# A change to a kernel

A Trainium2 kernel in raw Bass. Each change is traced through the code before it is run; then its result is given, and at the end why.

## The inputs

From the reference program:

~~~python
D_MODEL = 1024
BATCH = 1
SEQ = 512
DEPTH = 2
N_EVEN = (DEPTH + 1) // 2
N_ODD = DEPTH // 2
F32 = jnp.float32
NORM_EPS = 1e-6
D_FF = 2816
CONV_WIDTH = 4
LRU_WIDTH = D_MODEL // 2
LRU_BLOCKS = 8
LRU_BLOCK = LRU_WIDTH // LRU_BLOCKS
LRU_C = 8.0
RWKV_WIDTH = D_MODEL // 2
RWKV_HEADS = 8
RWKV_HEAD_DIM = RWKV_WIDTH // RWKV_HEADS
DECAY_RANK = 64
ICLR_RANK = 64
GATE_RANK = 128
RWKV_GN_EPS = 64e-5
SHIFT_WIDTH = 3 * RWKV_WIDTH + DECAY_RANK + ICLR_RANK + GATE_RANK
AB_IN = 2 * LRU_WIDTH + SHIFT_WIDTH
AB_MIX = LRU_WIDTH + RWKV_WIDTH
DN_HEADS = 8
DN_HEAD_DIM = 128
DN_WIDTH = DN_HEADS * DN_HEAD_DIM
DN_CHUNK = 64
C_IN = 4 * DN_WIDTH + 2 * DN_HEADS
kernel_name = 'hybrid_rglru_rwkv7_gdn_macaron'
~~~

The reference program's inputs, by name, type and shape:

~~~text
x: float32 [1, 512, 1024]
ffn_norm: float32 [2, 2, 1024]
ffn_w_gate: float32 [2, 2, 1024, 2816]
ffn_w_up: float32 [2, 2, 1024, 2816]
ffn_w_down: float32 [2, 2, 2816, 1024]
mix_norm: float32 [2, 1024]
final_norm: float32 [1024]
ab_w_in: float32 [1, 1024, 2816]
lru_conv_w: float32 [1, 4, 512]
lru_conv_b: float32 [1, 512]
lru_gate_a_w: float32 [1, 8, 64, 64]
lru_gate_a_b: float32 [1, 512]
lru_gate_x_w: float32 [1, 8, 64, 64]
lru_gate_x_b: float32 [1, 512]
lru_a_param: float32 [1, 512]
rwkv_mu: float32 [1, 1792]
rwkv_w0: float32 [1, 512]
rwkv_w2: float32 [1, 64, 512]
rwkv_a0: float32 [1, 512]
rwkv_a2: float32 [1, 64, 512]
rwkv_g2: float32 [1, 128, 512]
rwkv_k_k: float32 [1, 512]
rwkv_k_a: float32 [1, 512]
rwkv_r_k: float32 [1, 8, 64]
rwkv_ln_w: float32 [1, 512]
rwkv_ln_b: float32 [1, 512]
ab_w_out: float32 [1, 1024, 1024]
c_w_in: float32 [1, 1024, 4112]
dn_conv_w: float32 [1, 4, 3072]
dn_A_log: float32 [1, 8]
dn_dt_bias: float32 [1, 8]
dn_norm: float32 [1, 128]
c_w_out: float32 [1, 1024, 1024]
~~~

## The kernel

This version passes the check below. Parts that the changes do not touch are left out, as marked.

~~~python
from contextlib import ExitStack, contextmanager
import concourse.bass as bass
import numpy as np
from concourse import mybir
ALU = mybir.AluOpType
ACT = mybir.ActivationFunctionType
F32 = mybir.dt.float32
F32R = mybir.dt.float32r
P = 128
SEQ = 512
D_MODEL = 1024
D_FF = 2816
# ... lines 13 to 15 left out
AB_BLOCKS = 22
C_BLOCKS = 32
AB_ORDER = [*range(8), 20, 21, *range(12, 20), *range(8, 12)]
C_ORDER = [b + h for p in range(4) for b in (8, 0, 16) for h in (2 * p, 2 * p + 1)] + list(range(24, 32))
CHUNK = 64
NCHUNK = SEQ // CHUNK
TT = SEQ // P
HEADS = 8
# ... lines 24 to 26 left out
EPS = 1e-6
# ... lines 28 to 43 left out
def constants():
    s, t = np.meshgrid(np.arange(P), np.arange(P), indexing="ij")
    same = s // CHUNK == t // CHUNK
    mats = [s == t, s == s, same]
    pairs = [(s // (2 * m) == t // (2 * m)) & (s // m % 2 == 0) & (t // m % 2 == 1) for m in (1, 2, 4, 8, 16, 32)]
    halves = [m[:, :CHUNK] + m[:, CHUNK:] for m in (s == t, same & (s <= t), same & (s < t), *pairs)]
# ... lines 50 to 55 left out
        self.eng, self.sem, self.base, self.n = eng, sem, 0, 0
# ... lines 57 to 61 left out
    def link(self, ins):
        self.inc(ins)
        self.wait()
class Again:
    def __init__(self, name, sem, base):
        self.name, self.sem, self.base = name, sem, base
    def __call__(self, n):
        return self.sem, self.base + n
def layout(inputs):
    v = {k: np.asarray(a) for k, a in inputs.items()}
    def cols(a):
        return a.reshape(-1, P).transpose(1, 0)
    def blocks(w):
# ... lines 75 to 106 left out
def hybrid_trunk_kernel(nc, x, params, const, w_gate, w_up, w_down, ab_in, ab_out, lru_a, lru_x,
                        rwkv_wa, rwkv_g, c_in, c_tail, c_out, out, plan=("ffn0", "ab", "ffn1", "ffn2", "c", "ffn3")):
    units, base = [], {}
    for phase in plan:
# ... lines 111 to 117 left out
        else:
            first, last, count = (ab_in, ab_out, AB_BLOCKS) if phase == "ab" else (c_in, c_out, C_BLOCKS)
            units += [(first[b], KB * P) for b in range(count)]
# ... lines 121 to 132 left out
    with ExitStack() as ctx:
        arena_words = 53180
        ctx.enter_context(nc.sbuf_tensor("arena", [P, arena_words], F32))
# ... lines 136 to 143 left out
        ACT_AT = H_AT + 2 * KB * SEQ
# ... lines 145 to 164 left out
        def con(name):
            i = CONSTS.index(name) * P
            return CST[:, i:i + P]
        def half(name):
            i = len(CONSTS) * P + HALVES.index(name) * CHUNK
            return CST[:, i:i + CHUNK].unsqueeze(1).to_broadcast([P, NCHUNK, CHUNK])
# ... lines 171 to 177 stand in the diff
        landed = sem("constants_landed")
        x_landed = [sem(f"x_landed{i}") for i in range(KB // 2)]
        w_landed = [sem(f"weights_landed{s}") for s in range(RING)]
        hi_ready = sem("weights_hi_ready")
# ... lines 182 to 193 left out
        block = ctx.enter_context(nc.Block())
# ... lines 195 to 213 left out
        XTF = quad("XTF", ACT_AT + 5 * Q)
# ... lines 215 to 220 left out
        INV = [{k: at(f"{k}{b}", RAW_AT + (5 * b + n) * SEQ, [P, NCHUNK, CHUNK]) for n, k in enumerate(("TT", "TM", "XX", "XT", "IU"))}
# ... lines 222 to 238 left out
        lru_sq, lru_u2, lru_root, ya_ready, ya_hi, ya_lo, ya_kept = (sem("lru_sq"), sem("lru_u2"), sem("lru_root"),
                                                            sem("ya_ready"), sem("ya_hi"), sem("ya_lo"), sem("ya_kept"))
# ... lines 241 to 249 left out
        predict_mm, predict_added, solve_mm, solve_read, state_mm, state_ready = (sem("predict_mm"), sem("predict_added"), sem("solve_mm"), sem("solve_read"),
                                                    sem("state_mm"), sem("state_ready"))
# ... lines 252 to 257 left out
        def c_unit(name, k, n=TT):
            return at(name, ACT_AT + k * UW_, [P, n, P])
        O = at("O", ACT_AT, [P, HEADS, SEQ])
# ... lines 261 to 264 left out
        CS = []
        for s in range(2):
            k = 20 + 10 * s
            CS.append({
                "DT": c_unit(f"c_DT{s}", k), "ATT": c_unit(f"c_ATT{s}", k + 1),
                "OTOK": c_unit(f"c_OTOK{s}", k + 1),
                "TT": c_unit(f"c_TT{s}", k + 2),
                "UW": at(f"c_UW{s}", ACT_AT + (k + 2) * UW_, [P, TT, 2 * P]),
                "NS": c_unit(f"c_NS{s}", (35, 34)[s], 3),
                "MT": c_unit(f"c_MT{s}", k + 6, 2),
                "RHS": at(f"c_RHS{s}", ACT_AT + (k + 7) * UW_, [P, TT, 2 * P]),
                "KDT": c_unit(f"c_KDT{s}", k + 9),
            })
        def both(name, k):
            return at(name, ACT_AT + k * UW_, [P, NCHUNK, CHUNK])
# ... lines 280 to 285 stand in the diff
        GATE_C = at("GATE_C", TMP_AT, [P, 4, SEQ])
        CT = at("CT", SPARE_AT, [P, KB, 2 * HEADS])
        CTS = at("CTS", SPARE_AT + P, [P, 2, KB, 2 * HEADS], F32R)
        TL = at("TL", SPARE_AT + 3 * P, [P, 20, TT, HEADS])
        SC = at("SC", SPARE_AT, [P, 10, 2, TT])
        TANH = at("TANH", ACC_AT, [P, SEQ])
        TF = at("TF", TMP_AT + 3 * SEQ, [P, SEQ])
        BETA, GSUM = TL[:, 0], TL[:, 17]
        EG, KDEC, CD = TL[:, 4], TL[:, 5], TL[:, 6]
        KSS, LNK, SQK, OSS, OV, RN = (SC[:, k] for k in range(6))
# ... lines 296 to 317 left out
        c_kn, c_qn, c_sqk, c_ov, c_rn = (again(k) for k in ("c_kn", "c_qn", "c_sqk", "c_ov", "c_rn"))
        c_kk_mm, c_row_mm, c_dd, c_dexp, c_erow, c_tt, c_qk_mm, c_att, c_qe = (again(k) for k in (
            "c_kk_mm", "c_row_mm", "c_dd", "c_dexp", "c_erow", "c_tt", "c_qk_mm", "c_att", "c_qe"))
        c_ktr_mm, c_vtr_mm, c_ktok, c_vtok, c_ke, c_kdt, c_v = (again(k) for k in (
            "c_ktr_mm", "c_vtr_mm", "c_ktok", "c_vtok", "c_ke", "c_kdt", "c_v"))
        c_tm, c_xt1, c_x1, c_u_mm, c_iu, c_xx_mm, c_xx, c_xt, c_xt32_mm, c_xt32 = (again(k) for k in (
            "c_tm", "c_xt1", "c_x1", "c_u_mm", "c_iu", "c_xx_mm", "c_xx", "c_xt", "c_xt32_mm", "c_xt32"))
        c_tth, c_xtf_zero = again("c_tth"), again("c_xtf_zero")
        c_u21_mm, c_u21, c_xt64_mm, c_xt64, c_solve_mm, c_uw = (again(k) for k in (
            "c_u21_mm", "c_u21", "c_xt64_mm", "c_xt64", "c_solve_mm", "c_uw"))
        c_mt_mm, c_mt, c_n_mm, c_n, c_qw_mm, c_qw, c_scan_mm, c_state = (again(k) for k in (
            "c_mt_mm", "c_mt", "c_n_mm", "c_n", "c_qw_mm", "c_qw", "c_scan_mm", "c_state"))
        c_out_mm, c_osq, c_otok, c_ot_mm, c_o = (again(k) for k in ("c_out_mm", "c_osq", "c_otok", "c_ot_mm", "c_o"))
        def halves(ap):
            return ap.rearrange("p (t c) -> p t c", c=CHUNK)
        def token_cols(column):
            return column.unsqueeze(2).to_broadcast([P, TT, P])
# ... lines 335 to 338 left out
        def flat(t):
            return t[:, :, :].rearrange("p a b -> p (a b)")
# ... lines 341 to 347 left out
        def _(sp):
            def load(u, slot, src, cols):
                if fits(u - RING + 1):
                    sp.wait_ge(lo_ready, u - RING + 1)
                sp.dma_start(RAW[:, slot, 0:cols], src).then_inc(w_landed[slot], 16)
# ... lines 353 to 358 left out
            for phase in plan:
# ... lines 360 to 373 left out
                else:
                    count = AB_BLOCKS if phase == "ab" else C_BLOCKS
                    for j in range(0 if u0 else 1, count + KB):
                        if phase == "ab" and j == RING:
                            sp.wait_ge(unit_done, u0)
                            for half in range(2):
                                rows = slice(half * CHUNK, (half + 1) * CHUNK)
# ... lines 381 to 397 left out
        def _(pe):
            def unit(bank, c, i, src, rows, first, last, norm=None, ready=None, at_col=0, done=True):
                s = c % SPLIT
                pe.wait_ge(lo_ready, c + 4 * i + 1)
                for j, r in enumerate(rows):
                    cols = slice((at_col + j) * P, (at_col + j + 1) * P)
# ... lines 404 to 451 left out
            def pe_inverse_level(q, l, masked, gy):
# ... lines 453 to 463 left out
                for z in range(2):
# ... lines 465 to 469 left out
                    for r, blk in chunk_blocks():
                        cols = slice(blk * CHUNK, (blk + 1) * CHUNK)
# ... lines 472 to 483 left out
            for phase in plan:
# ... lines 485 to 499 left out
                if phase == "ab":
                    n, u0 = norm_of[phase], base[phase]
                    for t in range(AB_BLOCKS):
# ... lines 503 to 516 left out
                        if t >= AB_BLOCKS - 2:
                            k = t - (AB_BLOCKS - 2)
                            rows = slice(k * CHUNK, (k + 1) * CHUNK)
# ... lines 520 to 532 left out
                    for k, (src, need) in enumerate(((VF, 0), (KH, 3), (PINV, 6))):
# ... lines 534 to 538 left out
                        for j in range(TT):
# ... lines 540 to 543 left out
                            bank = BANK[(4 * k + j) % 2]
                            for r, c in chunk_blocks():
                                cc = slice(c * CHUNK, (c + 1) * CHUNK)
                                tr = pe.matmul(bank[r, cc], src[r, j, cc], con("ident")[r, r], start=True, stop=True)
# ... lines 548 to 578 left out
                    heads_of = [(b, slice(h * CHUNK, (h + 1) * CHUNK)) for b in range(4) for h in range(2)]
# ... lines 580 to 589 left out
                    for c in range(NCHUNK):
# ... lines 591 to 613 left out
                        if c < NCHUNK - 1:
                            for b, r in heads_of:
# ... lines 616 to 619 left out
                    for b in range(4):
                        pe.wait_ge(out_read, b + 1)
                        pe.matmul(BANK[b][:, :], con("ones_half"), YF[:, b, :], start=True, stop=True).then_inc(mean_mm, 1)
                    for b in range(4):
                        pe.wait_ge(out_sq_ready, b + 1)
                        pe.wait_ge(dev_ready, b + 1)
                        pe.matmul(BANK[4 + b][:, :], con("ones_half"), TMPQ[:, b, :], start=True, stop=True).then_inc(out_sq_mm, 1)
# ... lines 627 to 636 left out
                if phase == "c":
                    n, u0 = norm_of[phase], base[phase]
                    dense = iter(range(4 * C_BLOCKS))
                    def slot():
# ... lines 641 to 643 left out
                        unit(BANK[t % 2], u0 + t, 0, H_PARTS, (2 * k, 2 * k + 1), k == 0, k == 3, norm=n if t == 0 else None,
                             at_col=2 * k, done=k == 3)
# ... lines 646 to 653 left out
                    def tail_token_major():
                        pe.wait_ge(*tf_ready(1))
                        for j in range(TT):
                            tr = pe.transpose(BANK[7][:, j * 16:(j + 1) * 16], TF[0:2 * HEADS, j * P:(j + 1) * P],
                                              con("ident")[0:2 * HEADS, 0:2 * HEADS])
                        tr.then_inc(c_tail_mm.sem, 1)
                    def decay_sums():
                        pe.wait_ge(*c_decay(1))
                        flat_g = TL[:, 3].rearrange("p t h -> p (t h)")
                        pe.matmul(BANK[7][:, 128:160], con("causal"), flat_g, start=True, stop=True)
                        pe.matmul(BANK[7][:, 192:224], con("ones"), flat_g, start=True, stop=True).then_inc(gcum_mm.sem, 1)
# ... lines 665 to 675 stand in the diff
                        if p:
                            pe.wait_ge(*c_qw(2 * p - 1))
                        for s in range(2):
                            pe.wait_ge(*c_qsq(2 * p + s + 1))
                            for j in range(TT):
                                k = 4 * s + j
                                mm = pe.matmul(banks(0)[1][:, k:k + 1], QSQ[s][:, j * P:(j + 1) * P], con("ones")[:, 0:1],
                                               start=True, stop=True)
# ... lines 684 to 695 stand in the diff
                        cols = [slice(j * P, (j + 1) * P) for j in range(TT)]
                        for s in range(2):
                            b0, b1, b2 = banks(s)
                            pe.wait_ge(*c_silu(6 * p + s + 1))
                            pe.wait_ge(*c_qn(p + 1))
                            for c in cols:
# ... lines 702 to 704 left out
                        for s in range(2):
                            b0, b1, b2 = banks(s)
# ... lines 707 to 709 left out
                            for j, c in enumerate(cols):
                                mm = pe.matmul(b2[:, c], GSUM[:, j, h:h + 1].to_broadcast([P, P]), con("ident"), start=True, stop=True)
# ... lines 712 to 714 left out
                        for s in range(2):
                            b0, b1, b2 = banks(s)
                            pe.wait_ge(*c_dd(2 * p + s + 1))
                            pe.wait_ge(*c_erow(2 * p + s + 1))
                            for c in cols:
                                tr = pe.transpose(b2[:, c], K[s][:, c], con("ident"))
                            tr.then_inc(c_ktr_mm.sem, 1)
                        slot()
                        slot()
                        slot()
                        def query_products():
# ... lines 726 to 731 stand in the diff
                                mm.then_inc(c_qk_mm.sem, 1)
                        def values_turned():
                            for s in range(2):
                                b2 = banks(s)[2]
                                pe.wait_ge(*c_att(2 * p + s + 1))
                                pe.wait_ge(*c_silu(6 * p + 4 + s + 1))
# ... lines 738 to 752 stand in the diff
                                heads_back(p - 1)
                            if l == 1:
                                query_products()
# ... lines 756 to 778 stand in the diff
                            key_norms(p + 1)
                        slot()
# ... lines 781 to 788 stand in the diff
                        for s in range(2):
# ... lines 790 to 797 stand in the diff
                                if j % 2:
                                    mm.then_inc(c_solve_mm.sem, 1)
                        slot()
                        slot()
                        for s in range(2):
# ... lines 803 to 808 stand in the diff
                            mm.then_inc(c_mt_mm.sem, 1)
                            for j in range(3):
                                mm = pe.matmul(b0[:, cols[j]], CS[s]["KDT"][:, j, :], CS[s]["UW"][:, j, 0:P], start=True, stop=True)
                            mm.then_inc(c_n_mm.sem, 1)
                            for j in (1, 2, 3):
                                mm = pe.matmul(b1[:, cols[j - 1]], w[:, j, :], CS[s]["ATT"][:, j, :], start=True, stop=True)
                            mm.then_inc(c_qw_mm.sem, 1)
                        slot()
                        for k in range(2):
                            for s in range(2):
                                b0, b1, b2 = banks(s)
# ... lines 820 to 824 left out
                                pe.matmul(b2[:, cols[2 + k]], CS[s]["MT"][:, k, :], CS[s]["NS"][:, k, :],
                                          start=True, stop=True).then_inc(c_scan_mm.sem, 1)
                            slot()
                        for s in range(2):
                            b0, b1, b2 = banks(s)
                            pe.wait_ge(*c_state(4 * p + 2 + s + 1))
                            pe.wait_ge(*c_qw(2 * p + s + 1))
                            for j, c in enumerate(cols):
                                mm = pe.matmul(b0[:, c], CS[s]["ATT"][:, j, :], CS[s]["UW"][:, j, 0:P], start=True, stop=j == 0)
                                if j:
                                    mm = pe.matmul(b0[:, c], QQ[s][:, c], CS[s]["NS"][:, j - 1, :], start=False, stop=True)
# ... lines 836 to 856 left out
                    def mixed_rows(m, rows):
                        if m < 2 and rows[0] == 0:
# ... lines 859 to 872 left out
        def _(act):
            def split_hi(c, i):
                cols = units[c][1]
# ... lines 876 to 878 left out
                act.activation(WS[:, 0, c % SPLIT, 0:cols], RAW[:, c % RING, 0:cols], ACT.Copy).then_inc(hi_ready, 1)
# ... lines 880 to 904 left out
            def act_inverse(q):
                for l in range(5):
                    for z in range(2):
                        act.wait_ge(xx_mm[z], 5 * q + l + 1)
                        dst, bank = (INV[z]["XX"][:, :, :], BANK[4 * z]) if l < 4 else (XTF[:, 2 * q + z, :].rearrange("p (t c) -> p t c", c=CHUNK), BANK[4 * z + 1])
# ... lines 910 to 920 left out
            for phase in plan:
# ... lines 922 to 959 left out
                if phase == "ab":
# ... lines 961 to 1029 left out
                    for c in range(NCHUNK):
                        act.wait_ge(solve_mm, c + 1)
                        act.activation(GT[:, :, c * CHUNK:(c + 1) * CHUNK], BANK[2][:, 0:4 * CHUNK].rearrange("p (b v) -> p b v", v=CHUNK),
                                       ACT.Copy).then_inc(solve_read, 1)
                    act.wait_ge(out_mm, 4)
                    split_hi(u0 + AB_BLOCKS, 0)
                    act.activation(MIX_HI[:, 0:4, :], YA[:, :, :], ACT.Copy).then_inc(ya_hi, 1)
# ... lines 1037 to 1044 left out
                    act.activation(TMPQ[:, :, :], TMPQ[:, :, :], ACT.Exp, scale=-0.5).then_inc(decay_ready, 1)
                    for b in range(4):
                        act.wait_ge(mixed_ready, b + 1)
                        act.activation(MIX_HI[:, 4 + b, :], YF[:, b, :], ACT.Copy).then_inc(mixed_hi, 1)
                if phase == "c":
# ... lines 1050 to 1053 left out
                    def piece():
# ... lines 1055 to 1058 left out
                        if k == 1 and 0 <= t < 24:
# ... lines 1060 to 1063 left out
                            act.activation(c_place(t)[:, :], PAD[:, t % 2, 3:3 + SEQ], ACT.Copy,
                                           scale=par("dn_conv_w", 72 + C_ORDER[t])).then_inc(c_tap.sem, 1)
                        u = t - 1
                        if k == 2 and 0 <= u < C_BLOCKS:
# ... lines 1068 to 1070 left out
                            act.activation(TANH[:, :], c_place(u)[:, :] if u < 24 else c_place(u), ACT.Tanh,
                                           scale=0.5).then_inc(c_tanh.sem, 1)
                        v = t - 2
                        if k == 3 and 0 <= v < 24 and v % 6 < 4:
# ... lines 1075 to 1078 left out
                            act.activation((KSQ, QSQ)[kind][s][:, :], c_place(v)[:, :], ACT.Square).then_inc((c_ksq, c_qsq)[kind].sem, 1)
# ... lines 1080 to 1084 left out
                    def mixed_hi_copy(h):
                        act.wait_ge(*c_gated(h + 1))
                        act.activation(C_HI[:, h, :], O[:, h, :], ACT.Copy).then_inc(c_hi.sem, 1)
                    lo, hi = slice(0, CHUNK), slice(CHUNK, P)
                    def roots(p):
                        if p < 4:
                            act.wait_ge(*c_kn(p + 1))
                            step.inc(act.activation(LNK, KSS, ACT.Ln))
# ... lines 1093 to 1096 left out
                        if p < 4:
                            act.activation(SQK, LNK, ACT.Exp, scale=0.5, bias=float(np.log(0.5))).then_inc(c_sqk.sem, 1)
                        if p:
                            act.activation(RN, RN, ACT.Exp, scale=-0.5).then_inc(c_rn.sem, 1)
# ... lines 1101 to 1107 stand in the diff
                        roots(p)
                        piece()
                        for s in range(2):
                            b0, b1, b2 = banks(s)
                            act.wait_ge(*c_dd(2 * p + s + 1))
                            act.activation(CS[s]["DT"][:, :, :], CS[s]["DT"][:, :, :], ACT.Exp).then_inc(c_dexp.sem, 1)
                            act.activation(O[:, 2 * p + s, :], b2[:, :], ACT.Exp).then_inc(c_erow.sem, 1)
                        piece()
                        for s in range(2):
                            act.wait_ge(*c_tt(2 * p + s + 1))
                            for r in (lo, hi):
                                act.activation(C_TTH[r, TT * s:TT * (s + 1), :], CS[s]["TT"][r, :, r], ACT.Copy).then_inc(c_tth.sem, 1)
                        piece()
                        for s in range(2):
                            b0, b1, b2 = banks(s)
                            act.wait_ge(*c_ktr_mm(2 * p + s + 1))
                            act.activation(CS[s]["KDT"][:, :, :], quarters(b2[:, :]), ACT.Copy).then_inc(c_ktok.sem, 1)
# ... lines 1125 to 1131 stand in the diff
                                for s in range(2):
# ... lines 1133 to 1152 stand in the diff
                            for k in range(2):
                                act.wait_ge(*c_solve_mm(4 * p + 2 * s + k + 1))
                                for j in (2 * k, 2 * k + 1):
                                    ins = act.activation(CS[s]["UW"][:, j, :], (b0, b1)[k][:, j % 2 * 2 * P:(j % 2 + 1) * 2 * P],
                                                         ACT.Copy, scale=BR2[p % 2][:, s, j:j + 1])
                                ins.then_inc(c_uw.sem, 1)
# ... lines 1159 to 1161 left out
                        for s in range(2):
                            b0, b1, b2 = banks(s)
                            act.wait_ge(*c_n_mm(2 * p + s + 1))
                            act.activation(CS[s]["NS"][:, :, :], b0[:, 0:3 * P].rearrange("p (t c) -> p t c", t=3),
                                           ACT.Copy).then_inc(c_n.sem, 1)
# ... lines 1167 to 1169 left out
                        for s in range(2):
                            b0, b1, b2 = banks(s)
                            act.wait_ge(*c_out_mm(2 * p + s + 1))
                            for j in range(TT):
                                ins = act.activation(OSQ[s][:, j, :], b0[:, j * P:(j + 1) * P], ACT.Square,
                                                     accum_out=OSS[:, s, j:j + 1])
                            ins.then_inc(c_osq.sem, 1)
                        piece()
                    act.wait_ge(*c_tail_landed(16))
                    act.activation(CTS[:, 0, :, :], CT[:, :, :], ACT.Copy).then_inc(c_tail_hi.sem, 1)
                    for g in range(32):
                        piece()
                        if g == 18:
                            act.wait_ge(*tail_scaled(2))
                            step.link(act.activation(TL[:, 5], TL[:, 4], ACT.Abs))
                            act.activation(TL[:, 6], TL[:, 5], ACT.Exp, scale=-1.0).then_inc(al_act.sem, 1)
# ... lines 1186 to 1211 left out
        def _(pool):
            def residual(n, i, j):
# ... lines 1214 to 1218 left out
                pool.tensor_tensor(ACC[:, :], ACC[:, :], US[:, j, :], ALU.add).then_inc(acc_ready[j], 1)
# ... lines 1220 to 1290 left out
        def _(vec):
            def split_lo(c, i):
                cols = units[c][1]
# ... lines 1294 to 1361 left out
            for phase in plan:
# ... lines 1363 to 1590 left out
                if phase == "c":
# ... lines 1592 to 1597 left out
                    vec.tensor_tensor(CTS[:, 1, :, :], CT[:, :, :], CTS[:, 0, :, :].bitcast(F32), ALU.subtract).then_inc(c_tail_lo.sem, 1)
                    def tail():
# ... lines 1600 to 1605 left out
                        vec.tensor_tensor(TL[:, 4], TL[:, 11], PRM[:, db:db + HEADS].unsqueeze(1).to_broadcast([P, TT, HEADS]),
                                          ALU.add).then_inc(tail_scaled.sem, 1)
# ... lines 1608 to 1620 left out
                        step.link(vec.tensor_tensor(TL[:, 15], TL[:, 15], TL[:, 16], ALU.add))
                        vec.wait_ge(*al_act(2))
                        vec.scalar_tensor_tensor(TL[:, 3], TL[:, 15], -1.0, TL[:, 9, 0:1, :].to_broadcast([P, TT, HEADS]),
                                                 ALU.mult, ALU.mult).then_inc(c_decay.sem, 1)
                    pieces = iter(range(4 * C_BLOCKS + 8))
                    def gate(h):
                        vec.wait_ge(*c_silu(24 + h + 1))
                        vec.wait_ge(*c_o(h + 1))
                        vec.scalar_tensor_tensor(O[:, h, :], O[:, h, :], 0.5, GATE_C[:, h % 4, :], ALU.mult, ALU.mult).then_inc(c_gated.sem, 1)
                    def mixed_rest(h):
                        vec.wait_ge(*c_hi(h + 1))
                        vec.tensor_tensor(C_LO[:, h, :], O[:, h, :], C_HI[:, h, :].bitcast(F32), ALU.subtract).then_inc(c_lo.sem, 1)
                    def piece():
# ... lines 1634 to 1645 left out
                        if k == 2 and dst is not None:
                            vec.wait_ge(*c_z(t + 1))
                            vec.wait_ge(*c_tap(t + 1))
                            for r in (2, 1):
                                step.wait()
                                step.inc(vec.scalar_tensor_tensor(dst[:, :], pad[:, r:r + SEQ], par("dn_conv_w", 24 * r + C_ORDER[t]),
                                                                  dst[:, :], ALU.mult, ALU.add))
                        if k == 2 and 0 <= t - 26 < 6:
                            gate(t - 26)
                        if k == 3 and dst is not None:
                            step.wait()
                            vec.scalar_tensor_tensor(dst[:, :], pad[:, 0:SEQ], par("dn_conv_w", C_ORDER[t]), dst[:, :],
                                                     ALU.mult, ALU.add).then_inc(c_conv.sem, 1)
                        u = t - 1
                        if k == 3 and 0 <= u < C_BLOCKS:
                            x_ = KQV[u // 6 % 2][u % 6 // 2][u % 2][:, :] if u < 24 else GATE_C[:, u % 4, :]
                            vec.wait_ge(*c_tanh(u + 1))
                            vec.scalar_tensor_tensor(x_, TANH[:, :], 1.0, x_, ALU.add, ALU.mult).then_inc(c_silu.sem, 1)
                    def banks(s):
                        return BANK[2 + 3 * s:5 + 3 * s]
                    def key_norms(p):
# ... lines 1667 to 1673 stand in the diff
                                          ALU.mult).then_inc(c_kn.sem, 1)
                    def heads_of(bank):
                        return bank[:, 0:2 * TT].rearrange("p (s t) -> p s t", s=2)
                    def query_norms(p):
                        vec.wait_ge(*c_qn_mm(2 * p + 2))
                        vec.tensor_scalar(QN[p % 2], heads_of(banks(0)[1]), 4 * EPS, P * EPS, ALU.add, ALU.mult).then_inc(c_qn.sem, 1)
                    def out_sums(p):
# ... lines 1681 to 1684 left out
                        vec.wait_ge(*c_qn(p + 1))
                        vec.scalar_tensor_tensor(OV, OSS, 1.0 / P, QN[p % 2], ALU.mult, ALU.add).then_inc(c_ov.sem, 1)
                    def heads_scaled(p):
                        vec.wait_ge(*c_rn(p + 1))
# ... lines 1689 to 1694 stand in the diff
                        K, QQ, V = KQV[p % 2]
                        cols = [slice(j * P, (j + 1) * P) for j in range(TT)]
                        if p:
                            out_sums(p - 1)
                        piece()
                        for s in range(2):
                            b0, b1, b2 = banks(s)
                            h = 2 * p + s
                            vec.wait_ge(*c_row_mm(2 * p + s + 1))
                            for j, c in enumerate(cols):
                                ins = vec.scalar_tensor_tensor(CS[s]["DT"][:, j, :], b2[:, c], GSUM[:, j, h:h + 1], con("future"),
                                                               ALU.subtract, ALU.min)
                            ins.then_inc(c_dd.sem, 1)
                        vec.wait_ge(*c_kn(p + 1))
                        for s in range(2):
                            b0, b1, b2 = banks(s)
                            vec.wait_ge(*c_dexp(2 * p + s + 1))
                            vec.wait_ge(*c_kk_mm(2 * p + s + 1))
                            for j, c in enumerate(cols):
                                ins = vec.scalar_tensor_tensor(CS[s]["TT"][:, j, :], b1[:, c], BR2[p % 2][:, s, j:j + 1],
                                                               CS[s]["DT"][:, j, :], ALU.mult, ALU.mult)
                            ins.then_inc(c_tt.sem, 1)
# ... lines 1717 to 1719 left out
                        vec.tensor_tensor(C_XT[:, :, :], half("ident"), C_TM[:, :, :], ALU.subtract).then_inc(c_xt1.sem, 1)
                        vec.wait_ge(*c_xt1(p + 1))
                        turn(C_XX, C_XT).then_inc(c_x1.sem, 1)
# ... lines 1723 to 1727 left out
                        def query_decays():
                            for s in range(2):
# ... lines 1730 to 1732 left out
                                vec.tensor_tensor(CS[s]["ATT"][:, :, :], quarters(banks(s)[2][:, :]), CS[s]["DT"][:, :, :],
                                                  ALU.mult).then_inc(c_att.sem, 1)
                        def query_scaled(s):
                            vec.wait_ge(*c_erow(2 * p + s + 1))
                            vec.wait_ge(*c_qsq(2 * p + s + 1))
                            vec.tensor_tensor(QQ[s][:, :], QQ[s][:, :], O[:, 2 * p + s, :], ALU.mult).then_inc(c_qe.sem, 1)
# ... lines 1739 to 1751 stand in the diff
                        if p < 3:
                            key_norms(p + 1)
                        piece()
# ... lines 1755 to 1757 left out
                        for s in range(2):
                            b0, b1, b2 = banks(s)
                            h = 2 * p + s
                            vec.wait_ge(*c_mt_mm(2 * p + s + 1))
                            for k in range(2):
                                ins = vec.scalar_tensor_tensor(CS[s]["MT"][:, k, :], con("ident"), CD[:, k + 1, h:h + 1], b2[:, cols[k]],
                                                               ALU.mult, ALU.subtract)
                            ins.then_inc(c_mt.sem, 1)
                            vec.wait_ge(*c_qw_mm(2 * p + s + 1))
                            vec.wait_ge(*c_qe(2 * p + s + 1))
                            vec.tensor_tensor(QQ[s][:, P:SEQ], QQ[s][:, P:SEQ], b1[:, 0:3 * P], ALU.subtract).then_inc(c_qw.sem, 1)
                        piece()
                        for k in range(2):
                            for s in range(2):
                                b0, b1, b2 = banks(s)
                                vec.wait_ge(*c_n(2 * p + s + 1))
                                vec.wait_ge(*c_scan_mm(4 * p + 2 * k + s + 1))
                                vec.tensor_tensor(CS[s]["NS"][:, k + 1, :], CS[s]["NS"][:, k + 1, :], b2[:, cols[2 + k]],
                                                  ALU.add).then_inc(c_state.sem, 1)
# ... lines 1777 to 1780 left out
                    for g in range(32):
# ... lines 1782 to 1788 left out
                        if g == 29:
                            vec.wait_ge(*gcum_mm(1))
                            vec.tensor_copy(GSUM, BANK[7][:, 128:160].rearrange("p (t h) -> p t h", t=TT)).then_inc(gtok_ready.sem, 1)
                            vec.tensor_copy(TL[:, 19], BANK[7][:, 192:224].rearrange("p (t h) -> p t h", t=TT)).then_inc(gtok_ready.sem, 1)
                            vec.wait_ge(*gtok_ready(2))
                            vec.tensor_tensor(TL[:, 18], TL[:, 19], GSUM, ALU.subtract).then_inc(gtok_ready.sem, 1)
# ... lines 1795 to 1841 left out
~~~

## The check

Each version is built for the chip and then run in the instruction-level simulator with its race detector on. The run must end, and the outputs must be finite and agree with the reference within bounds. A version can fail by a data race, a semaphore race, a deadlock, NaN or inf, wrong values, a read of memory that it has not written, or a refusal by the build. The simulator fills memory that was never written with NaN and refuses most reads of bytes that still belong to an earlier tile.

## Change 1, to the kernel above

~~~diff
--- before.py
+++ after.py
@@ -171,7 +171,8 @@
         def par(name, i=0):
             c = PARAMS[name][0] + i
             return PRM[:, c:c + 1]
-        BANK = [ctx.enter_context(nc.psum_tensor(f"bank{i}", [P, SEQ], F32)) for i in range(8)]
+        PS = ctx.enter_context(nc.psum_tensor("banks", [P, 8, SEQ], F32))
+        BANK = [PS[:, i, :] for i in range(8)]
         GATE, UP, DOWN, SQ = BANK[0:2], BANK[2:4], BANK[4:6], BANK[6]
         def sem(name):
             return ctx.enter_context(nc.semaphore(name))
@@ -280,6 +281,17 @@
         C_TM, C_XT, C_IU, C_U21, C_TTH, C_XX = (both("c_TM", 23), both("c_XT", 33), both("c_IU", 26), both("c_U21", 26),
                                                 both("c_TTH", 34), both("c_XX", 35))
         XTF_C = at("c_XTF", ACT_AT + 24 * UW_, [P, 2 * TT, P])
+        HALF_BANK = TT * CHUNK
+        def two_banks(first, rows=slice(0, P), upper=False):
+            return PS[rows, first:first + 2, HALF_BANK * upper:HALF_BANK * (upper + 1)].rearrange("p b (e c) -> p b e c", c=CHUNK)
+        IDENT_BY_HEAD = half("ident").rearrange("p (b e) c -> p b e c", b=2)
+        def by_head(t, rows=slice(0, P), cols=slice(0, CHUNK)):
+            return t[rows, :, cols].rearrange("p (b e) c -> p b e c", b=2)
+        def crossed(r):
+            return slice(P - r.stop, P - r.start)
+        def head_block(first, rows, e, upper=False):
+            at_col = HALF_BANK * upper + e % TT * CHUNK
+            return PS[rows, first + e // TT, at_col:at_col + CHUNK]
         KSQ = [at(f"KSQ{s}", ACT_AT + (40 + s) * UW_, [P, SEQ]) for s in range(2)]
         QSQ = [at(f"QSQ{s}", ACT_AT + (42 + s) * UW_, [P, SEQ]) for s in range(2)]
         OSQ = [at(f"OSQ{s}", ACT_AT + (20 + 10 * s) * UW_, [P, TT, P]) for s in range(2)]
@@ -665,11 +677,13 @@
                     def banks(s):
                         return BANK[2 + 3 * s:5 + 3 * s]
                     def key_norms(p):
+                        if p:
+                            pe.wait_ge(*c_vtok(2 * p))
                         for s in range(2):
                             pe.wait_ge(*c_ksq(2 * p + s + 1))
                             for j in range(TT):
                                 k = 4 * s + j
-                                mm = pe.matmul(banks(1)[0][:, k:k + 1], KSQ[s][:, j * P:(j + 1) * P], con("ones")[:, 0:1],
+                                mm = pe.matmul(banks(1)[2][:, k:k + 1], KSQ[s][:, j * P:(j + 1) * P], con("ones")[:, 0:1],
                                                start=True, stop=True)
                             mm.then_inc(c_kn_mm.sem, 1)
                     def query_norms(p):
@@ -684,12 +698,13 @@
                             mm.then_inc(c_qn_mm.sem, 1)
                     lo, hi = slice(0, CHUNK), slice(CHUNK, P)
                     blocks = [(r, e, slice(e * CHUNK, (e + 1) * CHUNK)) for e in range(NCHUNK) for r in (lo, hi)]
+                    crossing = [(r, crossed(r) if e >= TT else r, e) for k in range(TT) for e in (k, TT + k) for r in (lo, hi)]
                     def heads_back(p):
                         for s in range(2):
-                            b0 = banks(s)[0]
+                            b2 = banks(s)[2]
                             pe.wait_ge(*c_otok(2 * p + s + 1))
                             for j in range(TT):
-                                tr = pe.transpose(b0[:, j * P:(j + 1) * P], CS[s]["OTOK"][:, j, :], con("ident"))
+                                tr = pe.transpose(b2[:, j * P:(j + 1) * P], CS[s]["OTOK"][:, j, :], con("ident"))
                             tr.then_inc(c_ot_mm.sem, 1)
                     def core(p):
                         K, QQ, V = KQV[p % 2]
@@ -726,6 +741,8 @@
                             for s in range(2):
                                 b2 = banks(s)[2]
                                 pe.wait_ge(*c_ktok(2 * p + s + 1))
+                                if p:
+                                    pe.wait_ge(*c_o(2 * (p - 1) + s + 1))
                                 pe.wait_ge(*c_silu(6 * p + 2 + s + 1))
                                 for c in cols:
                                     mm = pe.matmul(b2[:, c], K[s][:, c], QQ[s][:, c], start=True, stop=True)
@@ -738,15 +755,17 @@
                                 for c in cols:
                                     tr = pe.transpose(b2[:, c], V[s][:, c], con("ident"))
                                 tr.then_inc(c_vtr_mm.sem, 1)
-                        u_bank, x_bank, t_bank = banks(0)[1], banks(1)[1], banks(0)[0]
+                        u_bank, x_bank = banks(0)[1], banks(1)[1]
                         for l in range(5):
                             pe.wait_ge(*c_tm(6 * p + l + 2))
                             if l == 0:
                                 pe.wait_ge(*c_x1(p + 1))
+                                for r, e, c in blocks:
+                                    mm = pe.matmul(u_bank[r, c], C_TM[r, e, :], C_XX[r, e, :], start=True, stop=True)
                             else:
                                 pe.wait_ge(*c_xx(5 * p + l))
-                            for r, e, c in blocks:
-                                mm = pe.matmul(u_bank[r, c], C_TM[r, e, :], C_XX[r, e, :], start=True, stop=True)
+                                for r, f, e in crossing:
+                                    mm = pe.matmul(head_block(2, f, e), C_TM[r, e, :], C_XX[r, e, :], start=True, stop=True)
                             mm.then_inc(c_u_mm.sem, 1)
                             slot()
                             if l == 0 and p:
@@ -756,23 +775,24 @@
                             if l == 2:
                                 values_turned()
                             pe.wait_ge(*c_iu(5 * p + l + 1))
-                            if l:
+                            if l == 0:
+                                for r, e, c in blocks:
+                                    mm = pe.matmul(x_bank[r, c], C_XT[r, e, :], C_IU[r, e, :], start=True, stop=True)
+                            else:
                                 pe.wait_ge(*c_xt(4 * p + l))
-                            for r, e, c in blocks:
-                                mm = pe.matmul(x_bank[r, c], C_XT[r, e, :], C_IU[r, e, :], start=True, stop=True)
+                                for r, f, e in crossing:
+                                    mm = pe.matmul(head_block(5, r, e), C_XT[f, e, :], C_IU[f, e, :], start=True, stop=True)
                             mm.then_inc(c_xx_mm.sem, 1)
                             if l == 4:
-                                if p:
-                                    pe.wait_ge(*c_o(2 * p))
-                                for r, e, c in blocks:
-                                    mm = pe.matmul(t_bank[r, c], C_IU[r, e, :], C_XT[r, e, :], start=True, stop=True)
+                                for r, f, e in crossing:
+                                    mm = pe.matmul(head_block(2, r, e, upper=True), C_IU[f, e, :], C_XT[f, e, :], start=True, stop=True)
                                 mm.then_inc(c_xt32_mm.sem, 1)
                             slot()
                         pe.wait_ge(*c_xx(5 * p + 5))
                         for s in range(2):
                             for j in range(TT):
                                 e = TT * s + j
-                                mm = pe.matmul(u_bank[hi, e * CHUNK:(e + 1) * CHUNK], CS[s]["TT"][lo, j, hi], C_XX[lo, e, :],
+                                mm = pe.matmul(head_block(5, hi, e, upper=True), CS[s]["TT"][lo, j, hi], C_XX[lo, e, :],
                                                start=True, stop=True)
                         mm.then_inc(c_u21_mm.sem, 1)
                         if p < 3:
@@ -781,8 +801,7 @@
                         pe.wait_ge(*c_u21(p + 1))
                         pe.wait_ge(*c_xt32(2 * p + 2))
                         for e in range(NCHUNK):
-                            mm = pe.matmul(x_bank[lo, e * CHUNK:(e + 1) * CHUNK], C_U21[hi, e, :], XTF_C[hi, e, hi],
-                                           start=True, stop=True)
+                            mm = pe.matmul(head_block(5, lo, e), C_U21[hi, e, :], XTF_C[hi, e, hi], start=True, stop=True)
                         mm.then_inc(c_xt64_mm.sem, 1)
                         slot()
                         pe.wait_ge(*c_xt64(p + 1))
@@ -790,8 +809,6 @@
                             b0, b1, b2 = banks(s)
                             pe.wait_ge(*c_ke(2 * p + s + 1))
                             pe.wait_ge(*c_v(2 * p + s + 1))
-                            if s == 1 and p < 3:
-                                pe.wait_ge(*c_kn(p + 2))
                             for j in range(TT):
                                 mm = pe.matmul((b0, b1)[j // 2][:, j % 2 * 2 * P:(j % 2 + 1) * 2 * P], XTF_C[:, TT * s + j, :],
                                                CS[s]["RHS"][:, j, :], start=True, stop=True)
@@ -803,6 +820,8 @@
                             b0, b1, b2 = banks(s)
                             pe.wait_ge(*c_uw(4 * p + 2 * s + 2))
                             pe.wait_ge(*c_kdt(2 * p + s + 1))
+                            if s == 1 and p < 3:
+                                pe.wait_ge(*c_kn(p + 2))
                             w = CS[s]["UW"][:, :, P:2 * P]
                             for j in (1, 2):
                                 mm = pe.matmul(b2[:, cols[j - 1]], w[:, j, :], CS[s]["KDT"][:, j, :], start=True, stop=True)
@@ -1101,7 +1120,7 @@
                     def heads_back(p):
                         for s in range(2):
                             act.wait_ge(*c_ot_mm(2 * p + s + 1))
-                            act.activation(O[:, 2 * p + s, :], banks(s)[0][:, :], ACT.Copy, scale=par("dn_norm")).then_inc(c_o.sem, 1)
+                            act.activation(O[:, 2 * p + s, :], banks(s)[2][:, :], ACT.Copy, scale=par("dn_norm")).then_inc(c_o.sem, 1)
                     def banks(s):
                         return BANK[2 + 3 * s:5 + 3 * s]
                     def core(p):
@@ -1125,7 +1144,7 @@
                         piece()
                         piece()
                         piece()
-                        u_bank, x_bank, t_bank = banks(0)[1], banks(1)[1], banks(0)[0]
+                        x_bank = banks(1)[1]
                         for l in range(5):
                             piece()
                             if l == 2:
@@ -1133,20 +1152,23 @@
                                     act.wait_ge(*c_vtr_mm(2 * p + s + 1))
                                     act.activation(CS[s]["RHS"][:, :, 0:P], quarters(banks(s)[2][:, :]), ACT.Copy).then_inc(c_vtok.sem, 1)
                             act.wait_ge(*c_xx_mm(5 * p + l + 1))
-                            act.activation(C_XX[:, :, :], halves(x_bank[:, :]), ACT.Copy).then_inc(c_xx.sem, 1)
+                            if l == 0:
+                                act.activation(C_XX[:, :, :], halves(x_bank[:, :]), ACT.Copy).then_inc(c_xx.sem, 1)
+                            else:
+                                act.activation(by_head(C_XX), two_banks(5), ACT.Copy).then_inc(c_xx.sem, 1)
                             if l == 0 and p:
                                 heads_back(p - 1)
                             if l == 4:
                                 act.wait_ge(*c_xt32_mm(p + 1))
                                 act.wait_ge(*c_xtf_zero(1))
                                 for r in (hi, lo):
-                                    act.activation(XTF_C[r, :, r], halves(t_bank[r, :]), ACT.Copy).then_inc(c_xt32.sem, 1)
+                                    act.activation(by_head(XTF_C, r, r), two_banks(2, r, upper=True), ACT.Copy).then_inc(c_xt32.sem, 1)
                             piece()
                         act.wait_ge(*c_u21_mm(p + 1))
-                        act.activation(C_U21[hi, :, :], halves(u_bank[hi, :]), ACT.Copy, scale=-1.0).then_inc(c_u21.sem, 1)
+                        act.activation(by_head(C_U21, hi), two_banks(5, hi, upper=True), ACT.Copy, scale=-1.0).then_inc(c_u21.sem, 1)
                         piece()
                         act.wait_ge(*c_xt64_mm(p + 1))
-                        act.activation(XTF_C[lo, :, hi], halves(x_bank[lo, :]), ACT.Copy).then_inc(c_xt64.sem, 1)
+                        act.activation(by_head(XTF_C, lo, hi), two_banks(5, lo), ACT.Copy).then_inc(c_xt64.sem, 1)
                         piece()
                         for s in range(2):
                             b0, b1, b2 = banks(s)
@@ -1667,7 +1689,7 @@
                         if p:
                             vec.wait_ge(*c_sqk(p))
                         vec.wait_ge(*c_kn_mm(2 * p + 2))
-                        step.link(vec.tensor_scalar(KSS, heads_of(banks(1)[0]), 4 * EPS, None, ALU.add))
+                        step.link(vec.tensor_scalar(KSS, heads_of(banks(1)[2]), 4 * EPS, None, ALU.add))
                         step.link(vec.reciprocal(BR2[p % 2], KSS))
                         vec.wait_ge(*beta_ready(1))
                         vec.tensor_tensor(BR2[p % 2], BR2[p % 2], BETA[:, :, 2 * p:2 * p + 2].rearrange("p t s -> p s t"),
@@ -1689,6 +1711,12 @@
                         for s in range(2):
                             vec.tensor_tensor(CS[s]["OTOK"][:, :, :], quarters(banks(s)[0][:, :]), token_cols(RN[:, s, :]),
                                               ALU.mult).then_inc(c_otok.sem, 1)
+                    def turn_crossed():
+                        same, other = slice(0, HALF_BANK), slice(HALF_BANK, SEQ)
+                        vec.transpose(flat(C_XT)[:, same], flat(C_XX)[:, same])
+                        for r in (slice(0, CHUNK), slice(CHUNK, P)):
+                            ins = vec.transpose(flat(C_XT)[crossed(r), other], flat(C_XX)[r, other])
+                        ins.then_inc(c_xt.sem, 1)
                     def turn(dst, src):
                         return vec.transpose(flat(dst), flat(src))
                     def core(p):
@@ -1739,13 +1767,16 @@
                         u_bank = banks(0)[1]
                         for l in range(5):
                             vec.wait_ge(*c_u_mm(5 * p + l + 1))
-                            vec.tensor_tensor(C_IU[:, :, :], half("ident"), halves(u_bank[:, :]), ALU.subtract).then_inc(c_iu.sem, 1)
+                            if l == 0:
+                                vec.tensor_tensor(C_IU[:, :, :], half("ident"), halves(u_bank[:, :]), ALU.subtract).then_inc(c_iu.sem, 1)
+                            else:
+                                vec.tensor_tensor(by_head(C_IU), IDENT_BY_HEAD, two_banks(2), ALU.subtract).then_inc(c_iu.sem, 1)
                             if l == 1:
                                 query_decays()
                             piece()
                             if l < 4:
                                 vec.wait_ge(*c_xx(5 * p + l + 1))
-                                turn(C_XT, C_XX).then_inc(c_xt.sem, 1)
+                                turn_crossed()
                             if l in (3, 4):
                                 query_scaled(l - 3)
                             piece()
~~~

### Trace

1. Hunks in order.
- `BANK`: eight tensors become views of one `PS` [128, 8, 512] F32, 16 KiB per partition.
- Helpers: `two_banks`, `by_head`, `head_block`, `crossed`, `IDENT_BY_HEAD`.
- PE `key_norms`: bank 5 to bank 7, new wait `c_vtok(2 * p)` for p > 0.
- PE `crossing` list. `heads_back` transposes into banks 4 and 7 instead of 2 and 5.
- `query_products`: new wait on `c_o`.
- Levels 1 to 4: U in banks 2, 3; XX in banks 5, 6; the final transpose product in the upper halves of 2, 3. U21 goes to the upper halves of 5, 6, XT64 to the lower halves. The `c_o(2 * p)` wait at l == 4 goes.
- The `c_kn(p + 2)` wait moves from the solve to the MT product.
- ACT: matching reads. `heads_back` reads banks 4 and 7.
- Vector: key norms read bank 7; `turn_crossed` replaces `turn` in the levels; `C_IU` is formed from two banks.

2. Does the crossed layout stay consistent? `crossing` for k=0 gives (lo, lo, 0), (hi, hi, 0), (lo, hi, 4), (hi, lo, 4). At l=1, e=4, r=lo, U is `C_TM[lo,4]` by `C_XX[lo,4]`, landing in bank 3 on partitions hi, columns 0:64. `by_head(C_IU)` keeps partitions, so `C_IU[hi,4]` belongs to chunk r=lo. `turn_crossed` puts `C_XX[lo]` columns 256:512 at `C_XT[hi]`. XX reads `C_XT[f,4]` and `C_IU[f,4]` with f=hi and writes `head_block(5, lo, 4)`, bank 6. `C_XX` is therefore uncrossed again. The last trip, l=4, uses `C_XT` from l=3, also crossed, and writes bank 3 upper at r. `two_banks(2, r, upper=True)` reads that range. Values agree.

3. Does a 32×32 transpose suffice? The Trainium skill (VectorE page) gives only 32×32 blocks. The masks are m = 1, 2, 4, 8, 16, 32; the turn after l=3 (m=16) handles blocks of at most 32, and l=4 uses matmuls instead. The crossed pieces are [64, 256] at starts 0 and 64, whole blocks. Each instruction has one source, so the two-input quadrant hazard does not arise.

4. Are the new operands legal? `two_banks` is [P, 2, 4, 64], strides 512, 64, 1, collapsing to two free dimensions. `IDENT_BY_HEAD` splits a stride-zero dimension of 8. The tensor_tensor has one PSUM input. Each `head_block` output is 64 columns in one bank. No legality fault shows.

5. Row tiles sharing a bank and quadrant. U puts row tile lo into bank 3 partitions hi, and hi into lo; the upper transpose product uses the same pairing. U21 has row lo into partitions hi of bank 5, where XX used row hi; `pe.wait_ge(*c_xx(5 * p + 5))` separates them. XT64 follows `c_u21`. This closes.

6. Do the chain's banks free in time? Bank 3 at l=1 was read for `c_iu` at l=0, waited before XX. Bank 6 was read for `c_xx(5p+1)`, waited at the head of l=1. Banks 2 and 5 held the former p-1 output; `heads_back` at l=0 waits `c_otok` for s=0 and 1, covering both reads of b0. The upper product at l=4 follows `c_iu(5p+5)`. Solve into 2, 3, 5, 6 follows `c_xt32(2p+2)` and `c_xt64(p+1)`. These close.

7. Key norms in bank 7. For core p=0, `key_norms(1)` waits `c_vtok(2)`, the last read of bank 7. The MT product for s=1 waits `c_kn(2)`. Core 2 gives `c_vtok(6)` and `c_kn(4)`, also matching. For `key_norms(0)` there is no wait for readers of bank 7, which held `BANK[7][:, 128:160]` and 192:224 until Vector's g == 29 copies. The call site is left out, so that stays open.

8. `heads_back` in banks 4 and 7. What did b2 hold just before? Take p=1. PE transposes K into b2 and increments `c_ktr_mm`, to 3 and 4. ACT then waits `c_ktr_mm(3)`, `(4)` and copies `quarters(b2[:, :])` into KDT, raising `c_ktok`. PE runs three slots, waits `c_tm(8)` and `c_x1(2)`, issues U for l=0, one slot, and calls `heads_back(0)`.
Its only wait before `pe.transpose(b2[...], CS[s]["OTOK"]...)` is `c_otok(1)` or `(2)`.

9. Does `c_otok` imply `c_ktok`? `heads_scaled(0)` on Vector waits `c_rn(1)`. ACT raises that inside `roots(1)`, at the head of its core, before dexp, tth and ktok. So c_otok orders nothing after the ktok copy. Does `c_x1` imply it? It comes from `c_xt1` on Vector, fed by `C_TM`. The visible ACT input to that area is `c_tth`, also before ktok.
`c_iu(6)` is waited only after `heads_back`. The existing `pe.wait_ge(*c_ktok(2 * p + s + 1))` stands in `query_products` at l=1, too late for l=0. The printed waits leave the PE write to banks 4 and 7 unordered against ACT's read.

10. Could unseen lines supply the edge? The pool code making `C_TM`, parts of the bodies of `slot()` and `piece()`, and five Vector lines before `query_decays` are left out. A pool wait on `c_ktok` ahead of the second mask, or a dense slot depending on a later ACT piece, would order it. Nothing printed does.

11. The other side: `query_products` waits `c_o(2(p-1)+s+1)`, so ACT's read of the turned heads precedes QK in b2. ACT reads at l=0 after `c_ot_mm`. It closes without a cycle: `c_o` depends only on l=0 products already issued.

12. The last `heads_back(3)` uses banks 4 and 7 after `c_state` was waited for the output products, so the scan reads are done. Whether `mixed_rows` already accumulates in bank 4 or 7 then is left out.

13. Transpose ordering. Three Vector transposes with one increment on the last: the PSUM and TensorE pages state that VectorE's queue is strict FIFO, and the ranges written are disjoint. ACT overwrites `C_XX` only after XX at the next level, which waits `c_xt(4p+l)`. This closes.

14. Weighing. Arithmetic, shapes and the chain's bank reuse hold. The weakest place is step 8: head transposes moved into b2 at l=0 carry only the wait for the old b0, while ACT's copy of turned keys out of b2 is guarded one level later. That would be met at p=1 as an unordered PSUM read and write. Step 7's first norms and step 12 are lesser open points of the same kind. The forecast is a data race, with doubt because transitive orders may lie in omitted lines.

Verdict before the run: it fails with a data race (chance of passing: 42 in 100).

### Result

The version failed with a data race.

~~~text
PsumBankConflict: PSUM bank conflict (core 0): DVE READ(banks) and the earlier PE WRITE(banks) both use PSUM bank 7, partitions 0-31, and nothing orders them: the earlier instruction is PE instruction #7292 and engine DVE is only synchronized with PE instructions through #7284.
Prior Instruction I-5217 :  PE Matmult out=[dt.float32@banks_set+3591:[[4096, 128], [1, 1]]] in=[dt.float32@CST_59_set+128:[[2496, 128], [1, 1]], dt.float32@KSQ1_158_set+384:[[512, 128], [1, 128]]] start_tensor_calc=True stop_tensor_calc=True tile_size=(128, 128) tile_position=(0, 0)  update:S[lru_sq]++1
Current Instruction I-12052 : DVE TensorCopy wait:S[solve_read]>=9 out=[dt.float32@TL_166_set+544:[[640, 128], [1, 32]]] in=[dt.float32@banks_set+3712:[[4096, 128], [1, 32]]]  update:S[state_mm]++1
~~~

## Trying a fix

Step 7's open point is the fault: the PE write is the last key norm, 3591 = 7 * 512 + 7 with `KSQ1` offset 384. The DVE read, offset 3712, is `BANK[7][:, 128:160]`, waiting only for `gcum_mm`. Disjoint columns still share bank 7. Bank 5 for the sums separates them; steps 8 and core 0's rows need waits.

~~~diff
--- before.py
+++ after.py
@@ -673,6 +673,6 @@
                         pe.wait_ge(*c_decay(1))
                         flat_g = TL[:, 3].rearrange("p t h -> p (t h)")
-                        pe.matmul(BANK[7][:, 128:160], con("causal"), flat_g, start=True, stop=True)
-                        pe.matmul(BANK[7][:, 192:224], con("ones"), flat_g, start=True, stop=True).then_inc(gcum_mm.sem, 1)
+                        pe.matmul(BANK[5][:, 128:160], con("causal"), flat_g, start=True, stop=True)
+                        pe.matmul(BANK[5][:, 192:224], con("ones"), flat_g, start=True, stop=True).then_inc(gcum_mm.sem, 1)
                     def banks(s):
                         return BANK[2 + 3 * s:5 + 3 * s]
@@ -723,4 +723,5 @@
                             if p == 0:
                                 pe.wait_ge(*gtok_ready(3))
+                            pe.wait_ge(*c_kn(p + 1))
                             for j, c in enumerate(cols):
                                 mm = pe.matmul(b2[:, c], GSUM[:, j, h:h + 1].to_broadcast([P, P]), con("ident"), start=True, stop=True)
@@ -770,4 +771,5 @@
                             slot()
                             if l == 0 and p:
+                                pe.wait_ge(*c_ktok(2 * p + 2))
                                 heads_back(p - 1)
                             if l == 1:
@@ -1820,6 +1822,6 @@
                         if g == 29:
                             vec.wait_ge(*gcum_mm(1))
-                            vec.tensor_copy(GSUM, BANK[7][:, 128:160].rearrange("p (t h) -> p t h", t=TT)).then_inc(gtok_ready.sem, 1)
-                            vec.tensor_copy(TL[:, 19], BANK[7][:, 192:224].rearrange("p (t h) -> p t h", t=TT)).then_inc(gtok_ready.sem, 1)
+                            vec.tensor_copy(GSUM, BANK[5][:, 128:160].rearrange("p (t h) -> p t h", t=TT)).then_inc(gtok_ready.sem, 1)
+                            vec.tensor_copy(TL[:, 19], BANK[5][:, 192:224].rearrange("p (t h) -> p t h", t=TT)).then_inc(gtok_ready.sem, 1)
                             vec.wait_ge(*gtok_ready(2))
                             vec.tensor_tensor(TL[:, 18], TL[:, 19], GSUM, ALU.subtract).then_inc(gtok_ready.sem, 1)
~~~

The decay sums and first key norms now use different banks; bank 5 is free after `c_decay(1)`, and its next printed writer, XX at l == 1, comes after the rows that read `GSUM`. The waits on `c_kn` and `c_ktok` protect bank 7 and b2. New risks are a deadlock if a left-out piece runs later than expected, an unseen use of bank 5, and step 12's `mixed_rows`. The printed order favours a pass. Chance of passing: 72 in 100.

The patched version passed the check.

The run confirms that separating the decay sums from the first key norms cures the fault, with the crossed layout kept; the patched version was not run on a chip. "steps 8 and core 0's rows need waits" goes too far: both waits guess at left-out lines. For p > 0 the `c_kn` wait repeats the one before the MT product. That bank 5 is free after `c_decay(1)` also rests on left-out lines, though the passing run reported no conflict there. Nor did it report one for step 12's banks, whose order lies in left-out lines.

## Why change 1 failed

The deciding rule, from the message and the Trainium skill's PSUM page: a PE write and a Vector read in one bank and quadrant need an order, even at disjoint columns. Before the change the first norms used bank 5 while the decay sums lay in bank 7, so the two needed none. On a chip, if they overlap, the page gives `PSUM_COLLISION` and wrong read data.

The trace in hindsight. The class was right, but by a wrong cause: step 8 was ranked first. Step 7 came nearest and left its point open on the missing call site.

Step 14 is false in "Step 7's first norms and step 12 are lesser open points". The first norms are the reported fault, met before any `core`, while step 8 needs p = 1.

Step 8's order on `c_ktok` is missing from the printed lines. The run stopped before that point, so it does not tell whether a left-out line supplies it. The patched version adds `pe.wait_ge(*c_ktok(2 * p + 2))` before `heads_back(p - 1)`; whether its absence alone fails was not run. Steps 7, 10 and 12 rested on left-out lines.

To carry over. When a product moves to another PSUM bank, check every call, the first one before the loop included, against the other engines' accesses to that bank in the quadrants that it writes. A wait placed under `if p:` does not cover the call with p = 0, which needs its order from elsewhere if another engine's access conflicts with it.
